# A change to a kernel

A Trainium2 kernel in raw Bass. Each change is traced through the code before it is run; then its result is given, and at the end why.

## The inputs

From the reference program:

~~~python
D_MODEL = 1024
BATCH = 1
SEQ = 512
DEPTH = 1
GRID_W = 64
CTX_LEN = 256
N_HEADS = 8
N_KV_HEADS = 2
HEAD_DIM = 64
GQA_GROUP = N_HEADS // N_KV_HEADS
ATT_WIDTH = N_HEADS * HEAD_DIM
KV_WIDTH = N_KV_HEADS * HEAD_DIM
CONV_WIDTH = D_MODEL - ATT_WIDTH
CONV_GROUPS = 8
CONV_K = 3
WINDOW = 128
BLOCK = 128
ROPE_THETA = 10000.0
N_EXPERTS = 16
EC_CAPACITY_FACTOR = 2
D_EXPERT = 1024
EPS = 1e-6
IN_WIDTH = ATT_WIDTH + 2 * KV_WIDTH + 3 * CONV_WIDTH
SPLIT_POINTS = [ATT_WIDTH, ATT_WIDTH + KV_WIDTH, ATT_WIDTH + 2 * KV_WIDTH,
                ATT_WIDTH + 2 * KV_WIDTH + CONV_WIDTH, ATT_WIDTH + 2 * KV_WIDTH + 2 * CONV_WIDTH]
DEPTH_2 = 2
N_MIXERS = 2
N_POOL_LAYERS = (DEPTH_2 + 1) // 2
N_MLA_LAYERS = DEPTH_2 // 2
POOL_WINDOWS = (2, 4, 8, 16)
N_POOL_GROUPS = len(POOL_WINDOWS)
POOL_GROUP = D_MODEL // N_POOL_GROUPS
N_HEADS_2 = D_MODEL // 128
QK_NOPE = 128
QK_ROPE = 64
QK_HEAD = QK_NOPE + QK_ROPE
V_HEAD = 128
Q_LORA = 3 * D_MODEL // 4
Q_BLOCK = 128
def setup_inputs(seed=0):
    out = dict(first_inputs(seed))
    for name, value in second_inputs(seed + 1).items():
        if name != "x":
            out[name + "_2"] = value
    return out
def setup_inputs(seed=0):
    import zlib
    import numpy as np
    out = dict(_drawn_inputs(seed))
    spreads = {}
    factors = {'ctx': 3.254,
     'b_ada': 4.1,
     'sink': 8.0,
     'g_ffn': 2.806,
     'mla_q_norm_2': 8.0,
     'mla_kv_norm_2': 7.184,
     'mla_q_head_norm_2': 8.0,
     'mla_k_head_norm_2': 8.0}
    for name, (base, spread) in spreads.items():
        noise = np.random.default_rng([zlib.crc32(name.encode()), seed]).standard_normal(out[name].shape)
        drawn = base * np.exp(spread * noise) if base else spread * noise
        out[name] = __import__('jax').numpy.asarray(drawn.astype(out[name].dtype))
    for name, factor in factors.items():
        out[name] = (out[name] * factor).astype(out[name].dtype)
    return out
~~~

## The kernel

This version passes the check below. Parts that the changes do not touch are left out, as marked.

~~~python
from contextlib import ExitStack
import numpy as np
import concourse.bass as bass
from concourse import mybir
F32 = mybir.dt.float32
F32R = mybir.dt.float32r
I32 = mybir.dt.int32
ALU = mybir.AluOpType
ACT = mybir.ActivationFunctionType
AX_X = mybir.AxisListType.X
P = 128
T = 512
C = 256
D = 1024
KD = D // P
H, HD = 8, 64
NB = T // P
# ... lines 18 to 29 left out
_names = [("c", KD), ("cctx", KD), ("b_ada", 48), ("g_mix", KD), ("g_ffn", KD), ("conv_w", 12), ("sink", H),
          ("ffn1a", KD), ("ffn2a", KD), ("ffn1b", KD), ("ffn2b", KD), ("mixa", KD), ("mixb", KD),
          ("pool_scale", KD), ("q_norm", KQ), ("kv_norm", KKV), ("qh_nope", 1), ("qh_rope", 1),
          ("kh_nope", 1), ("kh_rope", 1), ("g_final", KD)]
COL, NCOLS = {}, 0
for _n, _k in _names:
    COL[_n] = (NCOLS, _k)
    NCOLS += _k
_tables = [("ident", P), ("turn", P), ("lower", H), ("one_row", 15), ("two_rows", 14), ("slot", SLOTS), ("inv_freq", 1), ("rcount", 15)]
TAB, NTAB = {}, 0
for _n, _k in _tables:
    TAB[_n] = (NTAB, _k)
# ... lines 42 to 62 stand in the diff
        t[:, TAB[name][0]:TAB[name][0] + TAB[name][1]] = v
    put("ident", np.eye(P))
    turn = np.zeros((P, P), np.float32)
    for g in range(0, P, 64):
        for d in range(32):
# ... lines 68 to 70 left out
    put("lower", np.repeat((np.arange(P) < 64)[:, None], H, 1))
    one, two = np.zeros((P, 15), np.float32), np.zeros((P, 14), np.float32)
# ... lines 73 to 76 left out
    put("slot", np.arange(1, SLOTS + 1))
    inv = (np.float32(1) / np.power(np.float32(10000), np.arange(0, 64, 2, dtype=np.float32) / np.float32(64))).astype(np.float32)
    bits = inv.view(np.int32).copy()
    bits[[5, 27]] -= 2
    put("inv_freq", np.tile(bits.view(np.float32), 4)[:, None])
    put("rcount", 1.0 / np.arange(1, 16, dtype=np.float32))
    i, j = np.arange(P)[:, None], np.arange(P)[None, :]
    zero = np.zeros((P, P), np.float32)
    ahead, behind = np.where(j >= i, 0, MASKED), np.where(j <= i, 0, MASKED)
    window = np.concatenate([zero, zero, ahead, zero, behind, zero, zero, zero, behind], 1).astype(np.float32)
    causal = np.concatenate([zero, zero, zero, np.where(j <= i, 0, MASKED)], 1).astype(np.float32)
    inv16 = (np.float32(10000.0) ** (-np.arange(16, dtype=np.float32) / np.float32(16))).astype(np.float32)
    tok = np.arange(T)
    ang = np.concatenate([(tok // 64).astype(np.float32)[:, None] * inv16, (tok % 64).astype(np.float32)[:, None] * inv16], -1)
    rope = np.concatenate([np.tile(np.cos(ang).T, (4, 1)), np.tile(np.sin(ang).T, (4, 1))], 1).astype(np.float32)
    select = np.zeros((MH, MH + MH // 2, P), np.float32)
# ... lines 93 to 96 left out
def build(nc, A, out):
    st = ExitStack()
    with st:
        def sem(name):
            return st.enter_context(nc.semaphore(name))
        base = 16512
        def place(name, shape, dt, at):
            return nc.alloc_sbuf_tensor_at(name, shape, dt, offset=base + at)
        def up(n):
            return (n + 31) // 32 * 32
        KB = 1024
        TILE = T * 4
        X0, HH, HL, G = 0, 16 * KB, 32 * KB, 48 * KB
# ... lines 110 to 113 left out
        CO = TM + 11 * TILE
        x = place("x", [P, KD, T], F32, X0)
        hH = place("hH", [P, KD, T], F32R, HH)
# ... lines 117 to 128 left out
        tabs = place("tabs", [P, NTAB], F32, CO + up(NCOLS * 4))
# ... lines 130 to 134 left out
        stat = place("stat", [P, 64], F32, c2 + 544 + 256 + 96)
# ... lines 136 to 158 left out
        catH, catL = hH, hL
        ring = place("ring", [P, 2 * RING, 1024], F32, G + 24 * KB)
        xt = place("xt", [P, NB, D], F32, G)
# ... lines 162 to 164 left out
        xs = place("xs", [P, D], F32, G + 16 * KB)
# ... lines 166 to 172 left out
        yH = place("yH", [P, D], F32R, G + 16 * KB)
        yL = place("yL", [P, D], F32R, TM)
# ... lines 175 to 183 left out
        top = place("top", [E, 8, 8], F32, TM + 4 * TILE + 512)
        wr = place("wr", [P, KD, E], F32, c2 + 1408)
        wr_gain = place("wr_gain", [P, KD, E], F32, c2 + 1920)
        wr_shift = place("wr_shift", [P, KD, E], F32, c2 + 2432)
        shift_row = place("shift_row", [P, E], F32, c2 + 2944)
# ... lines 189 to 198 stand in the diff
        nL = place("nL", [P, KD, T], F32R, G + 34 * KB)
        oH, oL = nH, nL
        qn = place("qn", [P, MH, T], F32, G + 50 * KB)
        qr = place("qr", [P, 4, T], F32, G + 66 * KB)
        pT2 = [place("pT2a", [P, NB, T], F32, G + 74 * KB), place("pT2b", [P, NB, T], F32, TM)]
# ... lines 204 to 212 left out
        V2 = place("V2", [P, NB, D], F32, HL)
# ... lines 214 to 220 left out
        pb = [pair[i // 2][:, 512 * (i % 2):512 * (i % 2) + 512] for i in range(8)]
        def col(name, k=0):
            return cols[:, COL[name][0] + k:COL[name][0] + k + 1]
        def tab(name, n=None):
            a, k = TAB[name]
            return tabs[:, a:a + (n or k)]
# ... lines 227 to 238 left out
        strip_hi, strip_lo, strip_used = sem("strip_hi"), sem("strip_lo"), sem("strip_used")
        out_taken = sem("out_taken")
        sq_done, ssq_done, norm_summed = sem("sq_done"), sem("ssq_done"), sem("norm_summed")
        std_done, rstd_done = sem("std_done"), sem("rstd_done")
        x_normed, rstd_both = sem("x_normed"), sem("rstd_both")
        h_raw, h_hi, h_lo = sem("h_raw"), sem("h_hi"), sem("h_lo")
# ... lines 245 to 260 left out
        spare_landed = [sem(f"spare_landed{i}") for i in range(SPARE)]
        pick_ready, pickg_ready, pg_turned, pgT_ready = sem("pick_ready"), sem("pickg_ready"), sem("pg_turned"), sem("pgT_ready")
        gathered, xs_act, xs_dve, xs_turned = sem("gathered"), sem("xs_act"), sem("xs_dve"), sem("xs_turned")
        xsT_act, xsT_dve, sil_done, hid_done = sem("xsT_act"), sem("xsT_dve"), sem("sil_done"), sem("hid_done")
        hid_turned, hidT_act, hidT_dve = sem("hid_turned"), sem("hidT_act"), sem("hidT_dve")
# ... lines 266 to 273 stand in the diff
        k_made, keyed, v_made, valued = sem("k_made"), sem("keyed"), sem("v_made"), sem("valued")
        qsum_copied, qsum_turned, qstat_step, qstat_std, scale_ready = sem("qsum_copied"), sem("qsum_turned"), sem("qstat_step"), sem("qstat_std"), sem("scale_ready")
        out_stored = sem("out_stored")
        W_IN, W_OUT, FFN1A = 0, 18, 26
        NFFN = 2 * KF + 2 * KD
        POOL = FFN1A + NFFN
        FFN2A = POOL + 4
# ... lines 281 to 298 left out
        T_MQ = T_MIN + 9
        T_MOUT = T_MQ + 12
        T_FFN2B = T_MOUT + KD
        NX, NCTX, NH2, NFIN, N1A, NMA, N2A, N1B, NMB, NKL, NQL, N2B = range(12)
        KT = [KD] * 9 + [KKV, KQ, KD]
        WID = [T, C] + [T] * 10
# ... lines 305 to 337 left out
        def count(it, before, per, n):
# ... lines 339 to 343 left out
        POOL_BANKS = ((1, 3, 4, 5), (0, 2, 6, 7))
        POOL_STRIP = (2, 3, 1, 0)
        SEQ = [2, 3, 4, 0, 1] + list(range(5, 18))
        K_AT, V_AT, Q_AT = 3, 4, {0: 0, 1: 1, 2: 2, 5: 3}
        ROT_AT = {2: 0, 3: 1, 4: 2, 5: 3, 6: 4}
        ROT_Q = [0, 1, 2, None, 3]
# ... lines 350 to 375 left out
        def _(sp):
            sp.dma_start(cols[:, :], A["cols"]).then_inc(cols_loaded, 16)
            def ada(a):
# ... lines 379 to 385 left out
                sp.dma_start(ada_tile(a), A["w_ada"][k * P:k * P + P, b * 1024:b * 1024 + 1024]).then_inc(ada_ready(a)[0], 16)
            def strip(n, src, it=None):
                if n >= STAGE:
                    sp.wait_ge(strip_lo, shifted(n - STAGE + 1, it))
                sp.dma_start(stage[:, n % STAGE, 0:width[n]], src).then_inc(strip_landed[n % STAGE], 16)
# ... lines 391 to 403 left out
            for a in range(16):
# ... lines 405 to 409 left out
                if a == 11:
                    sp.dma_start(tabs[:, :], A["tabs"][:, 0:NTAB]).then_inc(tabs_loaded, 16)
            strip(W_IN, A["w_in"][SEQ[0]])
            strip(W_IN + 1, A["w_in"][SEQ[1]])
            sp.dma_start(ctx[:, :, :], A["ctx"].rearrange("p (k t) -> p k t", k=KD)).then_inc(ctx_loaded, 16)
# ... lines 415 to 418 left out
            sp.dma_start(rope[:, :, :], A["rope"].rearrange("p (k t) -> p k t", k=2)).then_inc(rope_loaded, 16)
            sp.dma_start(wr[:, :, :], A["w_router"].rearrange("p (k e) -> p k e", k=KD)).then_inc(wr_loaded, 16)
            sp.wait_ge(mod_summed, 2)
            sp.dma_start(window[:, :], A["window"][:, 0:C + 3 * P]).then_inc(window_loaded, 16)
            sp.dma_start(window_first[:, :], A["window"][:, C + 3 * P:2 * C + 5 * P]).then_inc(window_loaded, 16)
# ... lines 424 to 428 left out
            def gate_tile(j):
                if j >= 2:
                    sp.wait_ge(ada_added, 24 + j - 1)
                sp.dma_start(gate_w[:, j % 2, :], A["w_ada"][j * P:j * P + P, 5 * 1024:6 * 1024]).then_inc(gate_landed[j % 2], 16)
# ... lines 433 to 445 left out
            def experts(d, it, slot):
                w = 2 * slot
                sp.dma_start(ring[:, w:w + 2, :], A["experts"][it, d].rearrange("p (e f) -> p e f", e=2)).then_inc(exp_landed[slot], 16)
            def spare_tile(i):
                sp.dma_start(spare[i][:, :, :], A["experts"][0, RING + i].rearrange("p (e f) -> p e f", e=2)).then_inc(spare_landed[i], 16)
# ... lines 451 to 458 left out
            sp.wait_ge(strip_used, FFN1A)
# ... lines 460 to 479 left out
                experts(d, PAIRS - 1, slot_of(d))
            sp.wait_ge(exp_used, LAST + 16)
            ffn_tiles(FFN1A, 0, None)
            ffn(FFN1A, 0, start=1)
# ... lines 484 to 490 stand in the diff
                strip(M_IN + n, A["mla_in"][LAT_ORDER[n]])
                if n == 4:
                    sp.wait_ge(strip_used, M_IN)
                    sp.dma_start(posi[:, :], A["positions"]).then_inc(pos_loaded, 16)
                    sp.dma_start(select[:, :, :], A["select"].rearrange("h (k p) -> h k p", p=P)).then_inc(select_loaded, 16)
            for n in range(2):
                strip(M_K + n, A["kv_up"][n])
            for n in range(12):
                strip(M_Q + n, A["q_up"][Q_ORDER[n]])
            for n in range(2):
                strip(M_V + n, A["kv_up"][2 + n])
            sp.wait_ge(h_lo, LO0[N2B])
            sp.dma_start(cmask[:, :], A["causal"]).then_inc(mask_loaded, 16)
            for n in range(8):
                strip(M_OUT + n, A["mla_out"][n])
# ... lines 506 to 509 left out
            sp.wait_ge(out_stored, 16 * KD)
        @block.gpsimd
        def _(pool):
            pool.memset(ones[:, :], 1.0).then_inc(ones_set, 1)
            pool.memset(eps[:, :], EPS).then_inc(ones_set, 1)
# ... lines 515 to 522 stand in the diff
        @block.scalar
        def _(act):
            def hi(n, it=None):
                if n >= N_STRIPS:
                    return
                landed = 16 * (n // STAGE + 1)
                act.wait_ge(strip_landed[n % STAGE], shifted(landed, it, 16))
                if FFN1A <= n < FFN1A + 2:
                    act.wait_ge(exp_used, LAST + 18)
                elif FFN1A + 2 <= n < FFN1A + 4 and it is None:
                    act.wait_ge(strip_used, FFN1A)
                elif n >= 2:
                    act.wait_ge(strip_used, shifted(n - 1, it))
                act.activation(halves(n)[0], stage[:, n % STAGE, 0:width[n]], ACT.Copy).then_inc(strip_hi, 1)
            def square(q, k, src):
                if SS0[q] + k >= 2:
                    act.wait_ge(ssq_done, SS0[q] + (k if k >= 2 else 0))
                act.activation(sq[:, (SQ0[q] + k) % 2, 0:WID[q]], src, ACT.Square).then_inc(sq_done, 1)
            def root(q, features, at=6):
# ... lines 542 to 545 left out
                act.activation(std[:, 0:WID[q]], pb[at][:, 0:WID[q]], ACT.Sqrt, bias=eps[:, 0:1], scale=1.0 / features)\
                   .then_inc(std_done, 1)
            def norm_hi(q, dst, shift=None):
                for k in range(KT[q]):
                    act.wait_ge(h_raw, RAW0[q] + k + 1)
                    src = hraw[:, (RAW0[q] + k) % 2, 0:WID[q]]
                    if shift is None:
                        ins = act.activation(dst[:, k, :], src, ACT.Copy)
                    else:
                        ins = act.activation(dst[:, k, :], src, ACT.Identity, bias=mod[:, shift + k:shift + k + 1])
                    ins.then_inc(h_hi, 1)
            def prepare(q, k, src, gain, it=None):
                g = k if it is None else it * 2 + k
                act.wait_ge(ssq_done, shifted(SS0[q] + k, it, 2) if k or it is not None else SS0[q])
                act.activation(sq[:, (SQ0[q] + k) % 2, :], src[:, g, :], ACT.Square).then_inc(sq_done, 1)
                a = COL[gain][0]
                scale = cols[:, a + k:a + k + 1] if it is None else cols[:, bass.ds(it * 2 + (a + k), 1)]
                dst = (nH if q == NQL else hH)[:, g, :]
                act.activation(dst, src[:, g, :], ACT.Copy, scale=scale).then_inc(h_hi, 1)
            def ffn(n0, t0, f, q):
                def inner(tile, it):
# ... lines 567 to 570 left out
                    act.activation(dst, gf[:, tile % 2, :], ACT.Copy).then_inc(g_hi, 1)
# ... lines 572 to 590 left out
                def added(m, it):
# ... lines 592 to 594 left out
                    else:
                        act.wait_ge(ssq_done, shifted(SS0[q1] + m, it, 2) if m or it is not None else SS0[q1])
                        src = x[:, m, :] if it is None else x[:, it * 2 + m, :]
                        act.activation(sq[:, (SQ0[q1] + m) % 2, :], src, ACT.Square).then_inc(sq_done, 1)
# ... lines 599 to 619 left out
            for half in range(2):
                act.activation(mod_row[:, half * 512:(half + 1) * 512], pb[half][0:2, :], ACT.Copy).then_inc(mod_rowed, 1)
# ... lines 622 to 624 left out
            for half in range(2, 4):
                act.activation(mod_row[:, half * 512:(half + 1) * 512], pb[half][0:2, :], ACT.Copy).then_inc(mod_rowed, 1)
            act.wait_ge(mod_ready, 2)
            act.wait_ge(gain_ready, 4)
            for k in range(KD):
                act.wait_ge(xn_done, k + 1)
                act.activation(hH[:, k, :], xn(k), ACT.Identity, bias=mod[:, k:k + 1], scale=gain1[:, k:k + 1]).then_inc(h_hi, 1)
# ... lines 632 to 634 left out
            def copy_out(s):
                if not by_copy(s):
                    return
                act.wait_ge(strip_used, s + 1)
                act.wait_ge(out_taken, s)
                ps = pb[bank(s)][:, :]
# ... lines 641 to 655 left out
            act.wait_ge(strip_used, 18)
            for k in range(4):
                act.wait_ge(out_taken, 9 + 3 * k)
                act.activation(catH[:, 4 + k, :], conv[:, k, :], ACT.Copy).then_inc(cat_hi, 1)
# ... lines 660 to 665 left out
            def att_turned(u):
# ... lines 667 to 670 left out
                if len(kv_tiles[n]) == 5:
                    act.activation(PT[:, j, 4, a * P:(a + 1) * P], pb[5][:, 0:P], ACT.Copy).then_inc(pt_fifth, 1)
                act.activation(PT[:, j, 0:4, a * P:(a + 1) * P],
                               pb[4 + 2 * (u % 2)][:, :].rearrange("p (k q) -> p k q", k=4), ACT.Copy).then_inc(pt_act, 1)
# ... lines 675 to 694 left out
            def token_out(k):
                act.wait_ge(x_turned, k + 1)
                act.activation(xt[:, :, k * P:(k + 1) * P], pb[4 + 2 * (k % 2)][:, :].rearrange("p (i f) -> p i f", i=NB), ACT.Copy)\
                   .then_inc(xt_ready, 1)
# ... lines 699 to 707 left out
            act.activation(stat[:, 16:20], pb[7][:, 0:NB], ACT.Sqrt, bias=eps[:, 0:1], scale=1.0 / D).then_inc(std_done, 1)
# ... lines 709 to 714 left out
            def tokens_out(it, p):
                act.wait_ge(gathered, count(it, p, 2, 1))
                act.activation(xs[:, 0:512], pb[6][:, :], ACT.Copy).then_inc(xs_act, 1)
            def tokens_turned(it, p):
                act.wait_ge(xs_turned, count(it, p, 2, 1))
                for k in range(4):
                    ins = act.activation(xsT[:, k, :], pb[2][:, k * P:(k + 1) * P], ACT.Identity, bias=mod[:, 24 + k:25 + k],
                                         scale=gain1[:, 16 + k:17 + k])
                ins.then_inc(xsT_act, 1)
            def silu(it, p):
                act.wait_ge(exp_used, count(it, p, 24, 16))
                for half in range(2):
                    act.activation(sil[:, half * 512:(half + 1) * 512], pb[half][:, :], ACT.Silu).then_inc(sil_done, 1)
            def hidden_turned(it, p):
                act.wait_ge(hid_turned, count(it, p, 2, 1))
                act.activation(hidT[:, 0:4, :], pb[0][:, :].rearrange("p (k s) -> p k s", k=4), ACT.Copy).then_inc(hidT_act, 1)
            def slot_gates(it, p):
                act.wait_ge(pg_turned, count(it, p, 1, 1))
                act.activation(pickgT[:, :], pb[6][:, :], ACT.Copy, accum_out=slot_gate).then_inc(pgT_ready, 1)
            def expert_out(it, p):
                act.wait_ge(exp_used, count(it, p, 24, 24))
                act.wait_ge(pgT_ready, count(it, p, 1, 1))
                for half in range(2):
                    act.activation(yH[:, half * 512:(half + 1) * 512], pb[4 + half][:, :], ACT.Copy, scale=slot_gate).then_inc(y_high, 1)
# ... lines 739 to 750 left out
            hi(FFN1A)
            hi(FFN1A + 1)
# ... lines 753 to 755 left out
            for k in range(KD):
                act.wait_ge(x_added, (PAIRS - 1) * KD + k + 1)
                act.activation(hH[:, k, :], x[:, k, :], ACT.Copy, scale=both_gains[:, k:k + 1]).then_inc(h_hi, 1)
                act.activation(squares[:, k, :], x[:, k, :], ACT.Square).then_inc(sq_done, 1)
                if k == 3:
                    hi(FFN1A + 2)
                if k == 5:
                    hi(FFN1A + 3)
            act.activation(stat[:, 24:25], eps[:, 0:1], ACT.Sqrt)
            hi(FFN1A + 4)
            act.wait_ge(norm_summed, NFIN + 1)
            act.activation(stat[:, 0:4], pb[7][:, 0:NB], ACT.Sqrt, bias=eps[:, 0:1], scale=1.0 / D).then_inc(std_done, 1)
            act.wait_ge(both_step, 2)
            act.activation(stat[:, 12:16], stat[:, 8:12], ACT.Sqrt, bias=eps[:, 0:1], scale=1.0 / D).then_inc(std_done, 1)
            ffn(*ffns[0])
            hi(POOL + 2)
# ... lines 772 to 790 stand in the diff
                hi(M_IN + j + 2)
                if j == 0:
                    root(NMB, D)
                act.wait_ge(out_taken, T_MIN + j + 1)
                if j < KKV:
# ... lines 796 to 803 left out
                if j >= 5:
                    prepare(NQL, j - 5, lat, "q_norm")
            for k in (4, 5):
                prepare(NQL, k, lat, "q_norm")
            def head_square(n, src):
# ... lines 809 to 812 left out
                act.activation(sq[:, n % 2, :], src, ACT.Square).then_inc(hq_sq, 1)
            def key_out(h):
# ... lines 815 to 817 left out
                else:
                    act.wait_ge(strip_used, M_K + g + 1)
                head_square(1 + h, pb[K_BANKS[g][m]][:, :])
                act.activation(kn[:, h, :], pb[K_BANKS[g][m]][:, :], ACT.Copy).then_inc(keyed, 1)
            def value_out(r):
# ... lines 823 to 825 left out
                else:
                    act.wait_ge(strip_used, M_V + g + 1)
                act.activation(V2[:, i, 512 * g:512 * g + 512], pb[V_BANKS[i]][:, :], ACT.Copy).then_inc(valued, 1)
            def qsum_out(group):
                act.wait_ge(hq_summed, (15, 21)[group])
                act.activation(qsum[group][:, :], pb[4 + group][0:4, :], ACT.Copy).then_inc(qsum_copied, 1)
# ... lines 832 to 871 left out
            def turn_out(u):
# ... lines 873 to 876 left out
                act.activation(pT2[h % 2][:, 0:b + 1, b * P:(b + 1) * P],
                               pb[2 + u % 2][:, 0:(b + 1) * P].rearrange("p (k q) -> p k q", q=P), ACT.Copy).then_inc(pt_act, 1)
            def head_out(h):
                act.wait_ge(pv_done, NB + h + 1)
                act.activation(oH[:, h, :], pb[4 + h % 2][:, :], ACT.Copy).then_inc(att_hi, 1)
# ... lines 882 to 893 left out
        def _(pe):
# ... lines 895 to 899 left out
            def weights(n, c, w=P):
                high, low = halves(n)
# ... lines 902 to 909 left out
            def whole(n, tile, kt, high, low, lows_of=None, heads_of=None):
# ... lines 911 to 918 left out
                mm.then_inc(strip_used, 1)
# ... lines 920 to 949 left out
            for s in range(2):
                feature(s, 6)
                feature(s, 7).then_inc(strip_used, 1)
            norm_sum(NCTX)
            for s in range(2, 18):
# ... lines 955 to 963 left out
                mm.then_inc(strip_used, 1)
                if s in ROT_AT:
                    r = ROT_AT[s]
                    src = kT[:, 0:T] if r == K_AT else qT[:, ROT_Q[r], :]
# ... lines 968 to 970 left out
                    pe.matmul(pb[4 + r % 2][:, :], tab("turn"), src, start=True, stop=True).then_inc(turned, 1)
# ... lines 972 to 1081 left out
            def gather(it, p):
                pe.wait_ge(pick_ready, count(it, p, 1, 1))
# ... lines 1084 to 1088 left out
            def turn_tokens(it, p):
                for half, copied in enumerate((xs_act, xs_dve)):
                    pe.wait_ge(copied, count(it, p, 1, 1))
# ... lines 1092 to 1095 left out
            def scatter(it, p, k):
                if k == 0:
                    pe.wait_ge(one_hot, count(it, p, 1, 1))
                if k % 4 == 0:
                    pe.wait_ge(y_low, count(it, p, 2, 1 + k // 4))
                if k >= 2:
                    pe.wait_ge(x_added, count(it, p, KD, k - 1))
                pe.matmul(pb[7 - k % 2][:, :], yH[:, k * P:(k + 1) * P], pickT[:, :], start=True, stop=False)
                pe.matmul(pb[7 - k % 2][:, :], yL[:, k * P:(k + 1) * P], pickT[:, :], start=False, stop=True).then_inc(scattered, 1)
            def weights_of(it, p, d):
# ... lines 1106 to 1113 left out
                pe.wait_ge(exp_landed[slot], count(it, p, 32, 16 * loads))
                return ring[:, 2 * slot:2 * slot + 2, :]
            def gate_up(it, p):
                for k in range(KD):
                    if k == 0:
                        pe.wait_ge(xsT_act, count(it, p, 1, 1))
                        pe.wait_ge(xsT_dve, count(it, p, 1, 1))
# ... lines 1121 to 1132 left out
            def turn_hidden(it, p):
                for half in range(2):
                    pe.wait_ge(hid_done, count(it, p, 2, half + 1))
# ... lines 1136 to 1139 left out
            def down(it, p):
                for k in range(8):
                    if k == 0:
                        pe.wait_ge(hidT_act, count(it, p, 1, 1))
                    if k == 4:
                        pe.wait_ge(hidT_dve, count(it, p, 1, 1))
# ... lines 1146 to 1152 left out
                    if k == 5:
                        pe.wait_ge(pickg_ready, count(it, p, 1, 1))
# ... lines 1155 to 1160 left out
            with pe.Fori(0, PAIRS - 1) as i:
# ... lines 1162 to 1166 left out
                pe.wait_ge(x_added, count(i, 0, KD, KD))
# ... lines 1168 to 1172 left out
            for k in range(KD):
                pe.wait_ge(h_lo, LO0[NFIN] + k + 1)
                for part in range(2):
                    mm = three(pb[bank(T_FFN1A) + part][:, :], weights(FFN1A + part, k * P), (hH[:, k, :], hL[:, k, :]), k == 0, k == KD - 1)
                    if k == KD - 1:
                        mm.then_inc(strip_used, 1)
# ... lines 1179 to 1195 left out
            def ffn(n0, t0, f, q):
                lows = LO0[q]
                def inner(tile, it, waits):
                    for part in range(2):
# ... lines 1200 to 1209 left out
                        mm.then_inc(strip_used, 1)
                def outer(m, it):
                    t = t0 + KF + m
                    for half in range(2):
# ... lines 1214 to 1221 left out
                        mm.then_inc(strip_used, 1)
# ... lines 1223 to 1235 left out
            def token_product(g):
                half = g // 2
                high, low = (w[:, (POOL + g) % 2, 0:4 * P].rearrange("p (m k c) -> p m k c", m=2, k=2) for w in (wH, wL))
                pe.wait_ge(strip_lo, POOL + g + 1)
                if g == 2:
                    pe.wait_ge(out_taken, T_POOL)
                for i in range(NB):
                    if g == 2 and i == 3:
                        pe.wait_ge(std_done, NMA + 1)
                    for k in range(2):
                        if i == 0:
                            pe.wait_ge(h_lo, LO0[NMA] + 2 * g + k + 1)
                        lhs = (hH[:, 2 * g + k, i * P:(i + 1) * P], hL[:, 2 * g + k, i * P:(i + 1) * P])
                        mm = three(pb[POOL_BANKS[half][i]][:, 256 * (g % 2):256 * (g % 2) + 256], lhs,
                                   (high[:, :, k, :], low[:, :, k, :]), k == 0, k == 1)
                mm.then_inc(strip_used, 1)
            def token_norm():
                pe.wait_ge(ssq_done, SS0[NMA] + KT[NMA] + 1)
                for i in range(NB):
                    mm = pe.matmul(pb[7][:, i:i + 1], ssq[:, i * P:(i + 1) * P], ones[:, 0:1], start=True, stop=True)
                mm.then_inc(norm_summed, 1)
            def window_mean(m):
# ... lines 1258 to 1278 stand in the diff
            token_norm()
            token_product(2)
            token_product(3)
            for m in range(KD):
# ... lines 1283 to 1285 left out
            for j in range(9):
                whole(M_IN + j, T_MIN + j, KD, hH, hL, lows_of=LO0[NMB] if j == 0 else None)
# ... lines 1288 to 1291 left out
            def turn(r, src):
# ... lines 1293 to 1300 left out
                pe.matmul(pb[7 - r % 2][:, :], tab("turn"), src, start=True, stop=True).then_inc(turned, 1)
# ... lines 1302 to 1324 left out
            def keys_of(g, m):
# ... lines 1326 to 1340 left out
                mm.then_inc(k_made if m < 3 else strip_used, 1)
            def queries(s):
# ... lines 1343 to 1355 left out
                mm.then_inc(strip_used, 1)
            def values_of(g, i):
# ... lines 1358 to 1368 left out
                mm.then_inc(v_made if i < 3 else strip_used, 1)
# ... lines 1370 to 1449 left out
        def _(dve):
            def lo(n, it=None):
                if n >= N_STRIPS:
                    return
                dve.wait_ge(strip_hi, shifted(n + 1, it))
                w = width[n]
                high, low = halves(n)
                dve.tensor_tensor(low, stage[:, n % STAGE, 0:w], high, ALU.subtract).then_inc(strip_lo, 1)
# ... lines 1458 to 1461 left out
            def add(q, k, it=None, src=None):
                dve.wait_ge(sq_done, shifted(SQ0[q] + k + 1, it, 2))
                dve.wait_ge(ssq_done, shifted(SS0[q] + k + 1, it, 2))
                w = WID[q]
                dve.tensor_tensor(ssq[:, 0:w], ssq[:, 0:w], sq[:, (SQ0[q] + k) % 2, 0:w] if src is None else src, ALU.add).then_inc(ssq_done, 1)
# ... lines 1467 to 1488 left out
            def lowered(q, k, src, gain, it=None):
                g = k if it is None else it * 2 + k
                a = COL[gain][0]
                scale = cols[:, a + k:a + k + 1] if it is None else cols[:, bass.ds(it * 2 + (a + k), 1)]
                high, low = (nH, nL) if q == NQL else (hH, hL)
# ... lines 1494 to 1574 left out
            for s in range(2, 18):
# ... lines 1576 to 1578 left out
                ps = pb[bank(s)][:, :]
# ... lines 1580 to 1661 left out
            def residual(n0, t0, q, gain, after=None):
                clear(q)
                for s in range(KD):
# ... lines 1665 to 1667 left out
                    ps = pb[bank(t0 + s)][:, :]
# ... lines 1669 to 1753 left out
            def tokens_out(it, p):
                dve.wait_ge(gathered, count(it, p, 2, 2))
                dve.tensor_copy(xs[:, 512:1024], pb[7][:, :]).then_inc(xs_dve, 1)
            def tokens_turned(it, p):
                dve.wait_ge(xs_turned, count(it, p, 2, 2))
# ... lines 1759 to 1762 left out
            def hidden(it, p):
                for half in range(2):
                    dve.wait_ge(sil_done, count(it, p, 2, half + 1))
                    c = half * 512
                    dve.tensor_tensor(hid[:, c:c + 512], sil[:, c:c + 512], pb[2 + half][:, :], ALU.mult).then_inc(hid_done, 1)
            def hidden_turned(it, p):
                dve.wait_ge(hid_turned, count(it, p, 2, 2))
                dve.tensor_copy(hidT[:, 4:8, :], pb[1][:, :].rearrange("p (k s) -> p k s", k=4)).then_inc(hidT_dve, 1)
            def expert_out(it, p):
                for half in range(2):
                    dve.wait_ge(y_high, count(it, p, 2, half + 1))
                    at = slice(half * 512, half * 512 + 512)
                    dve.scalar_tensor_tensor(out=yL[:, at], in0=pb[4 + half][:, :], scalar=slot_gate, in1=yH[:, at],
                                             op0=ALU.mult, op1=ALU.subtract).then_inc(y_low, 1)
                for k in range(KD):
                    dve.wait_ge(scattered, count(it, p, KD, k + 1))
# ... lines 1779 to 1785 left out
            def one_hots(it, p):
                dve.wait_ge(pgT_ready, count(it, p, 1, 1))
# ... lines 1788 to 1791 left out
            with dve.Fori(0, PAIRS - 1) as i:
                dve.wait_ge(gathered, count(i, 0, 2, 2))
# ... lines 1794 to 1806 left out
            def both(k):
                dve.wait_ge(h_hi, HI0[NFIN] + k + 1)
                dve.scalar_tensor_tensor(out=hL[:, k, :], in0=x[:, k, :], scalar=both_gains[:, k:k + 1], in1=hH[:, k, :],
                                         op0=ALU.mult, op1=ALU.subtract).then_inc(h_lo, 1)
# ... lines 1811 to 1850 left out
            def ffn(n0, t0, f, q):
                def inner(tile, it):
                    dve.wait_ge(strip_used, shifted(n0 + 2 * tile + 2, it))
# ... lines 1854 to 1862 left out
                    dve.tensor_tensor(gL[:, g, :], gf[:, s, :], gH[:, g, :], ALU.subtract).then_inc(g_lo, 1)
# ... lines 1864 to 1892 left out
                def outer(m, it):
                    dve.wait_ge(strip_used, shifted(d0 + 2 * m + 2, it))
# ... lines 1895 to 1901 left out
                def down(e, it):
                    lo(d0 + e + 2, it)
                    lo(d0 + e + 3, it)
                    outer(e // 2, it)
                    lo(d0 + e + 4, it)
                    lo(d0 + e + 5, it)
                    outer(e // 2 + 1, it)
                with dve.Fori(0, KD // 2 - 1) as i:
                    down(0, i)
                down(2 * KD - 4, None)
            ffn(*ffns[0])
            lo(POOL + 2)
            lo(POOL + 3)
# ... lines 1915 to 1940 stand in the diff
            rest = 2 * np.pi - 6.28125
            second = float(np.float32(np.floor(rest * 2 ** 20) / 2 ** 20))
            third = float(np.float32(rest - second))
            magic = 1.5 * 2.0 ** 23
            def angles_turns():
# ... lines 1946 to 1950 left out
                dve.tensor_scalar(turns[:, :], ang[:, :], float(1 / (2 * np.pi)), magic, ALU.mult, ALU.add).then_inc(angle, 1)
                dve.wait_ge(angle, 3)
                dve.tensor_scalar(turns[:, :], turns[:, :], -magic, None, ALU.add).then_inc(angle, 1)
            def angles_rest():
# ... lines 1955 to 1959 left out
                pi = float(np.nextafter(np.float32(np.pi), np.float32(0)))
# ... lines 1961 to 1965 left out
                dve.tensor_scalar(turns[:, :], turns[:, :], -1.0, float(np.float32(np.pi / 2)), ALU.mult, ALU.add).then_inc(angle, 1)
            k_gain = stat[:, 56:57]
            for j in range(9):
                s = LAT_ORDER[j]
                lo(M_IN + j + 2)
# ... lines 1971 to 1974 left out
                dve.wait_ge(strip_used, M_IN + j + 1)
# ... lines 1976 to 1980 left out
                if j == 3:
                    angles_rest()
                    dve.wait_ge(out_taken, T_MIN + 3)
                    dve.tensor_scalar(krope[:, :], lat[:, 8, :], col("kh_rope"), None, ALU.mult).then_inc(gained, 1)
                    dve.tensor_tensor(k_gain, col("qh_nope"), col("kh_nope"), ALU.mult).then_inc(gained, 1)
# ... lines 1986 to 1995 left out
            def head_scale(h):
                dve.wait_ge(spread, h + 1)
                ps = pb[6 + h % 2]
# ... lines 1999 to 2001 left out
                dve.tensor_tensor(kr[part, h, :], krope[part, :], ps[part, :], ALU.mult).then_inc(hq_out, 1)
# ... lines 2003 to 2026 left out
            for s in range(12):
# ... lines 2028 to 2031 left out
                dve.wait_ge(strip_used, M_Q + s + 1)
                ps = pb[bank(T_MQ + s)][:, :]
                if s in Q_ROPE:
                    dve.tensor_scalar(qr[:, Q_ROPE[s], :], ps, col("qh_rope"), None, ALU.mult).then_inc(out_taken, 1)
                else:
                    dve.tensor_copy(qn[:, Q_NOPE[s], :], ps).then_inc(out_taken, 1)
# ... lines 2038 to 2071 left out
            for u in range(MH * NB + LAG + 3):
# ... lines 2073 to 2079 left out
                if head_at(u - LAG - 3) is not None:
                    h = head_at(u - LAG - 3)
                    dve.wait_ge(att_hi, NB + h + 1)
                    dve.tensor_tensor(oL[:, h, :], pb[4 + h % 2][:, :], oH[:, h, :], ALU.subtract).then_inc(att_lo, 1)
            residual(M_OUT, T_MOUT, N2B, lambda m: ones[:, 0:1], "ffn2b")
            ffn(*ffns[3])
def kernel(**inputs):
# ... lines 2087 to 2133 left out
    tabs, window, causal, rope, select = shape_tables()
# ... lines 2135 to 2168 left out
~~~

## The check

Each version is built for the chip and then run in the instruction-level simulator with its race detector on. The run must end, and the outputs must be finite and agree with the reference within bounds. A version can fail by a data race, a semaphore race, a deadlock, NaN or inf, wrong values, a read of memory that it has not written, or a refusal by the build. The simulator fills memory that was never written with NaN and refuses most reads of bytes that still belong to an earlier tile. The race detector takes semaphore waits and drains, with what follows from them, as order. Queue order serves between TensorE's matmuls and transposes, except in the row-tile case below; on another engine it does not order a compute instruction's write after an earlier compute instruction's read, whatever the distance. It also counts as data races, when nothing orders them, two engines on one PSUM bank and 32-partition quadrant, reads included; two matmuls from different row tiles of one tiling mode into one bank and quadrant; and two Pool instructions in which different Q7 cores both read or both write the same 16 partitions, the cores being counted from each operand's start partition. A wait on an engine's compute instruction covers its earlier compute instructions. Most reads of SBUF or PSUM bytes last written under another tensor's name are refused, padding included.

## Change 1, to the kernel above

~~~diff
--- before.py
+++ after.py
@@ -42,21 +42,16 @@
     NTAB += _k
 WINDOWS = (2, 4, 8, 16)
 EDGE = 16
-BAND_FIRST, BAND_REST, BAND_BEFORE, BAND_LOW = 0, 4 * P, 8 * P, 8 * P + 4 * EDGE
-NBAND = 8 * P + 8 * EDGE
+SPAN = P + EDGE
+NBAND = 8 * SPAN
 def window_means():
-    i, j = np.arange(P)[:, None], np.arange(P)[None, :]
-    first, rest, before, low = [], [], [], []
+    i, j = np.arange(P)[:, None], np.arange(SPAN)[None, :]
+    tables = []
     for w in WINDOWS:
         inside = (i <= j) & (j < i + w)
-        count = np.minimum(np.arange(P) + 1, w).astype(np.float32)
-        whole = (inside / count - (i == j)).astype(np.float32)
-        high = (whole.view(np.int32) & np.int32(-4096)).view(np.float32)
-        first.append(high)
-        low.append((whole - high)[:, 0:EDGE])
-        rest.append((inside / np.float32(w) - (i == j)).astype(np.float32))
-        before.append((((j + P) < i + w) / np.float32(w)).astype(np.float32)[:, 0:EDGE])
-    return np.concatenate(first + rest + before + low, 1).astype(np.float32)
+        for count in (np.minimum(np.arange(SPAN) + 1, w).astype(np.float32), np.float32(w)):
+            tables.append((inside / count - (i == j)).astype(np.float32))
+    return np.concatenate(tables, 1).astype(np.float32)
 def shape_tables():
     t = np.zeros((P, NTAB), np.float32)
     def put(name, v):
@@ -189,10 +184,10 @@
         assert base + c2 + 3008 <= 229368
         gH = place("gH", [P, KF, T], F32R, G)
         gL = place("gL", [P, KF, T], F32R, G + KF * TILE)
-        tokH = place("tokH", [P, NB, D], F32R, G)
-        tokL = place("tokL", [P, NB, D], F32R, G + 16 * KB)
-        band_raw = place("band_raw", [P, NBAND], F32, G + 32 * KB)
-        band = place("band", [P, NBAND], F32R, G + 37 * KB)
+        tok = place("tok", [P, NB, D], F32, G)
+        band = place("band", [P, NBAND], F32, G + 37 * KB)
+        zero = place("zero", [1, P + T], F32R, G + 42 * KB)
+        squares2 = place("squares2", [P, KD, T], F32, G + 56 * KB)
         lat = place("lat", [P, 9, T], F32, G)
         kr = place("kr", [P, MH, T], F32, G)
         nH = place("nH", [P, KD, T], F32R, G + 18 * KB)
@@ -266,8 +261,8 @@
         y_high, y_low, scattered, x_added = sem("y_high"), sem("y_low"), sem("scattered"), sem("x_added")
         one_hot = sem("one_hot")
         final_added, both_step, both_spread = sem("final_added"), sem("both_step"), sem("both_spread")
-        band_loaded, band_ready = sem("band_loaded"), sem("band_ready")
-        tok_hi, tok_lo, pooled = sem("tok_hi"), sem("tok_lo"), sem("pooled")
+        band_loaded, zero_set = sem("band_loaded"), sem("zero_set")
+        tok_act, tok_dve, pooled = sem("tok_act"), sem("tok_dve"), sem("pooled")
         pos_loaded, mask_loaded, angle, sines = sem("pos_loaded"), sem("mask_loaded"), sem("angle"), sem("sines")
         hq_sq, hq_summed, hq_std, hq_rstd, hq_out = sem("hq_sq"), sem("hq_summed"), sem("hq_std"), sem("hq_rstd"), sem("hq_out")
         kr_cleared, gained, select_loaded, spread = sem("kr_cleared"), sem("gained"), sem("select_loaded"), sem("spread")
@@ -484,7 +479,7 @@
             for n in range(4):
                 strip(POOL + n, A["pool_w"][POOL_STRIP[n]])
             sp.wait_ge(strip_used, POOL)
-            sp.dma_start(band_raw[:, :], A["tabs"][:, NTAB:NTAB + NBAND]).then_inc(band_loaded, 16)
+            sp.dma_start(band[:, :], A["tabs"][:, NTAB:NTAB + NBAND]).then_inc(band_loaded, 16)
             ffn(FFN2A, 1)
             ffn(FFN1B, 2)
             for n in range(9):
@@ -515,8 +510,6 @@
             pool.wait_ge(mod_summed, 2)
             pool.memset(kZ[64:128, 0, :], 0.0).then_inc(kz_cleared, 1)
             pool.memset(kZ[0:64, 1, :], 0.0).then_inc(kz_cleared, 1)
-            pool.wait_ge(band_loaded, 16)
-            pool.tensor_copy(band[:, :], band_raw[:, :]).then_inc(band_ready, 1)
             pool.wait_ge(h_lo, LO0[N2B])
             pool.wait_ge(sq_done, SQ0[N2B])
             pool.memset(kr[:, :, :], 0.0).then_inc(kr_cleared, 1)
@@ -772,19 +765,21 @@
             hi(POOL + 3)
             act.wait_ge(norm_summed, NMA + 1)
             act.activation(stat[:, 0:NB], pb[7][:, 0:NB], ACT.Sqrt, bias=eps[:, 0:1], scale=1.0 / D).then_inc(std_done, 1)
-            def token_hi(half):
+            def token_out(half):
                 act.wait_ge(strip_used, POOL + 2 * half + 2)
                 act.wait_ge(rstd_done, NMA + 1)
-                for i in range(NB):
-                    act.activation(tokH[:, i, 512 * half:512 * half + 512], pb[POOL_BANKS[half][i]][:, :], ACT.Copy,
-                                   scale=stat[:, NB + i:NB + i + 1]).then_inc(tok_hi, 1)
-            token_hi(0)
+                for i in range(2):
+                    act.activation(tok[:, i, 512 * half:512 * half + 512], pb[POOL_BANKS[half][i]][:, :], ACT.Copy,
+                                   scale=stat[:, NB + i:NB + i + 1]).then_inc(tok_act, 1)
+            token_out(0)
             hi(POOL + 4)
-            token_hi(1)
-            hi(POOL + 5)
+            token_out(1)
             for m in range(KD):
                 act.wait_ge(out_taken, T_POOL + m + 1)
-                prepare(N2A, m, x, "ffn2a")
+                act.activation(hH[:, m, :], x[:, m, :], ACT.Copy, scale=col("ffn2a", m)).then_inc(h_hi, 1)
+                act.activation(squares2[:, m, :], x[:, m, :], ACT.Square).then_inc(sq_done, 1)
+                if m == 2:
+                    hi(POOL + 5)
             ffn(*ffns[1])
             ffn(*ffns[2])
             for j in range(9):
@@ -1258,21 +1253,15 @@
                 g, half = m // 2, m // 4
                 ps = pb[POOL_BANKS[half][m % 4]]
                 if m % 4 == 0:
-                    pe.wait_ge(band_ready, 1)
-                    pe.wait_ge(tok_lo, NB * (half + 1))
-                before = band[:, BAND_BEFORE + EDGE * g:BAND_BEFORE + EDGE * (g + 1)]
+                    pe.wait_ge(band_loaded, 16)
+                    pe.wait_ge(zero_set, 1)
+                    pe.wait_ge(tok_act, 2 * (half + 1))
+                    pe.wait_ge(tok_dve, 2 * (half + 1))
+                pe.matmul(ps[:, :], zero[:, 0:P], zero[:, P:P + T], start=True, stop=False)
                 for i in range(NB):
-                    c = (BAND_REST if i else BAND_FIRST) + P * g
-                    high, low = tokH[:, i, m * P:(m + 1) * P], tokL[:, i, m * P:(m + 1) * P]
-                    pe.matmul(ps[:, i * P:(i + 1) * P], high, band[:, c:c + P], start=True, stop=False)
-                    pe.matmul(ps[:, i * P:(i + 1) * P], low, band[:, c:c + P], start=False, stop=False)
-                    edge = ps[:, i * P:i * P + EDGE]
-                    if i == 0:
-                        c = BAND_LOW + EDGE * g
-                        mm = pe.matmul(edge, high, band[:, c:c + EDGE], start=False, stop=True)
-                    else:
-                        pe.matmul(edge, tokH[:, i - 1, m * P:(m + 1) * P], before, start=False, stop=False)
-                        mm = pe.matmul(edge, tokL[:, i - 1, m * P:(m + 1) * P], before, start=False, stop=True)
+                    n = SPAN if i < NB - 1 else P
+                    c = SPAN * (2 * g + min(i, 1))
+                    mm = pe.matmul(ps[:, i * P:i * P + n], tok[:, i, m * P:(m + 1) * P], band[:, c:c + n], start=False, stop=(i == NB - 1))
                 mm.then_inc(pooled, 1)
             token_product(0)
             token_product(1)
@@ -1915,26 +1904,26 @@
             dve.wait_ge(std_done, NMA + 1)
             dve.reciprocal(stat[:, NB:2 * NB], stat[:, 0:NB]).then_inc(rstd_done, 1)
             clear(N2A)
-            def token_lo(half):
+            def token_out(half):
+                dve.wait_ge(strip_used, POOL + 2 * half + 2)
                 dve.wait_ge(rstd_done, NMA + 1)
-                for i in range(NB):
-                    dve.wait_ge(tok_hi, NB * half + i + 1)
-                    dve.scalar_tensor_tensor(out=tokL[:, i, 512 * half:512 * half + 512], in0=pb[POOL_BANKS[half][i]][:, :],
-                                             scalar=stat[:, NB + i:NB + i + 1], in1=tokH[:, i, 512 * half:512 * half + 512],
-                                             op0=ALU.mult, op1=ALU.subtract).then_inc(tok_lo, 1)
-            token_lo(0)
+                for i in range(2, NB):
+                    dve.tensor_scalar(tok[:, i, 512 * half:512 * half + 512], pb[POOL_BANKS[half][i]][:, :], stat[:, NB + i:NB + i + 1], None,
+                                      ALU.mult).then_inc(tok_dve, 1)
+            token_out(0)
             lo(POOL + 4)
-            token_lo(1)
-            lo(POOL + 5)
+            token_out(1)
             for m in range(KD):
                 dve.wait_ge(pooled, m + 1)
                 dve.scalar_tensor_tensor(out=x[:, m, :], in0=pb[POOL_BANKS[m // 4][m % 4]][:, :], scalar=col("pool_scale", m),
                                          in1=x[:, m, :], op0=ALU.mult, op1=ALU.add).then_inc(out_taken, 1)
                 if m:
-                    add(N2A, m - 1)
                     lowered(N2A, m - 1, x, "ffn2a")
-            add(N2A, KD - 1)
+                if m == 3:
+                    lo(POOL + 5)
             lowered(N2A, KD - 1, x, "ffn2a")
+            for k in range(KD):
+                add(N2A, k, src=squares2[:, k, :])
             ffn(*ffns[1])
             ffn(*ffns[2])
             whole_turn = float(np.float32(6.28125))
~~~

### Trace

1. The diff in order.
- Tables: `BAND_*` give way to `SPAN = P + EDGE` = 144 and `NBAND = 8 * SPAN` = 1152. `window_means` makes eight tables of 144 columns.
- Places: `tokH`, `tokL`, `band_raw` and the F32R `band` go. In come F32 `tok` at G, F32 `band` at G+37 KB, F32R `zero` [1, 640] at G+42 KB, and `squares2` at G+56 KB.
- Semaphores: `band_ready`, `tok_hi`, `tok_lo` go. `zero_set`, `tok_act`, `tok_dve` come.
- SP: the band DMA lands in `band` directly.
- Pool: the wait on `band_loaded` and the copy into `band` go.
- ACT: `token_out` takes i = 0, 1. The `prepare(N2A, ...)` call becomes a Copy into `hH` and a Square into `squares2`. `hi(POOL + 5)` moves to m == 2.
- PE: `window_mean` waits on the new semaphores, clears the bank by a zero matmul, then adds four band matmuls.
- DVE: `token_out` takes i = 2, 3. `lo(POOL + 5)` moves to m == 3, and the `add` calls follow the loop.

2. Table width. The old `NBAND` was 8·128 + 8·16 = 1152, and the new one is 8·144 = 1152. `window_means` concatenates 4 windows × 2 counts × 144 = 1152 columns. The DMA slice `A["tabs"][:, NTAB:NTAB + NBAND]` therefore matches `band`.

3. Band indices. `c = SPAN * (2 * g + min(i, 1))`. For m = 0, i = 0: g = 0, c = 0, n = 144. For m = 0, i = 1: c = 144. For m = 7, i = 3: g = 3, c = 144·7 = 1008, n = 128, end 1136. Output columns for i = 2 are 256..399, and for i = 3 they are 384..511. All lie inside one 512-column bank.

4. Band values. With j up to 143, `inside` is i <= j < i + w. For j >= 128 this selects the tail tokens of the block feeding the next block's first outputs. The first table's count at j >= 128 is w, and the diagonal is absent because i < 128. The arithmetic of the overlap is consistent.

5. Placement of the new tensors. `tok` takes 4·1024·4 = 16 KB, G to G+16 KB. `band` takes 4608 bytes, G+37 KB to G+41.5 KB. `zero` takes 640·4 = 2560 bytes, G+42 KB to G+44.5 KB. `squares2` takes 16 KB, G+56 KB to G+72 KB. These do not overlap each other. What else of the neighbouring code lives at G+56 KB is partly left out; `qn` and `qr` there belong to a later layer.

6. Does the direct DMA into `band` race with earlier users of G+37 KB? It follows `sp.wait_ge(strip_used, POOL)`, so the PE work of the first FFNs is over. The PE consumer now has `pe.wait_ge(band_loaded, 16)`, the full increment of one DMA, which by the Trainium skill's DMA page is the value at which all data has landed. No fault appears in the printed lines.

7. Token copies, half 0. ACT reads banks 1 and 3, DVE reads banks 4 and 5. Half 1: ACT reads 0 and 2, DVE 6 and 7. No bank is shared by the two engines. Each side waits `strip_used` >= POOL + 2·half + 2 and `rstd_done` >= NMA + 1, which covers the products and the reciprocal. For half 1, bank 7 is also the norm bank, and PE waits `std_done` before i == 3, so ACT's root has read it.

8. Counts for those copies. ACT increments `tok_act` twice per half, DVE `tok_dve` twice per half. PE waits for 2 at m = 0 and for 4 at m = 4. These can be met. Within that stretch `hi(POOL + 4)` waits `strip_used` >= POOL + 3, given by `token_product(2)`, which does not wait on the new copies. `lo(POOL + 4)` then follows. That stretch makes progress.

9. The zero matmul: `pe.matmul(ps[:, :], zero[:, 0:P], zero[:, P:P + T], start=True, stop=False)`. Contraction over one partition, 128 output rows, 512 columns. It sets up the whole bank as a first matmul, and the band matmuls with `start=False` then add, overlaps included, as the Trainium skill's PSUM page describes for `first_mm`. Its operand is `zero`, so the question is who writes `zero` and who raises `zero_set`.

10. Search for the writer. The Pool program is printed from `ones` and `eps` through the hunk, which keeps `kZ` and `kr` memsets and adds nothing. The ACT hunk adds `tok`, `hH` and `squares2` writes only. The DVE hunk adds `tok` writes and moved calls only. SP adds no DMA into `zero`.

11. Could a left-out line do it? `zero_set` and the placed tensor `zero` are new names in this diff, and lines outside the hunks are unchanged from a passing kernel that did not create either through the printed declarations. Could a hunk itself be missing? The header offsets: 484→479 is −5, 515→510 is −5, 8→6 lines gives −7, 772→765 is −7, 19→21 gives −5, 1258→1253 is −5, 21→15 gives −11, 1915→1904 is −11. Every shift is accounted for by the shown hunks. The local array `zero` in `shape_tables` is a NumPy name and writes nothing on chip.

12. Consequence at m = 0. PE passes `band_loaded` at 16, then reaches `pe.wait_ge(zero_set, 1)` with the semaphore at 0 and no instruction that increments it. PE stops before reading `zero`, so the unwritten bytes are never touched. `pooled` stays 0, DVE stops at `dve.wait_ge(pooled, 1)`, and ACT at `act.wait_ge(out_taken, T_POOL + 1)`. SP later stalls on strip reuse.

13. Remaining place: the late `add` calls. They read `squares2[:, k, :]` after waiting `sq_done` for SQ0 + k + 1, raised by ACT's Square. `hi(POOL + 5)` at m == 2 needs `out_taken` T_POOL + 3, which DVE gives before `lo(POOL + 5)` at m == 3, so there is no cycle there. All of this lies after the stalled wait.

14. Weighing. The unmet `zero_set` wait is certain on every schedule and comes before the read of unwritten `zero`. Nothing printed ahead of it shows a race or an illegal operand. The forecast is a hang at PE's `zero_set` wait.

Verdict before the run: it deadlocks (chance of passing: 3 in 100).

### Result

The version deadlocked.

~~~text
DeadlockException: Deadlock detected!
simulate(): machine quiescent with 23 timeline(s) still parked — deadlock:
  core 0 I-1043: parked on SemWait { wait: SyncWait { sync_type: semaphore, id: 142, ant_name: Some("h_lo"), wait_mode: sem_ge_imm, wait_value: Some(64), wait_reg: None }, receive_overhead_ns: 8 }
  core 0 I-1768: parked on SemWait { wait: SyncWait { sync_type: semaphore, id: 132, ant_name: Some("out_taken"), wait_mode: sem_ge_imm, wait_value: Some(57), wait_reg: None }, receive_overhead_ns: 8 }
  core 0 I-5122: parked on SemWait { wait: SyncWait { sync_type: semaphore, id: 227, ant_name: Some("zero_set"), wait_mode: sem_ge_imm, wait_value: Some(1), wait_reg: None }, receive_overhead_ns: 12 }
  core 0 I-715: parked on SemWait { wait: SyncWait { sync_type: semaphore, id: 130, ant_name: Some("strip_lo"), wait_mode: sem_ge_reg, wait_value: None, wait_reg: Some("SP_tmp_712") }, receive_overhead_ns: 0 }
  core 0 I-9068: parked on SemWait { wait: SyncWait { sync_type: semaphore, id: 230, ant_name: Some("pooled"), wait_mode: sem_ge_imm, wait_value: Some(1), wait_reg: None }, receive_overhead_ns: 7 }
[cut]
~~~

## Trying a fix

Step 12 holds: I-5122 is PE parked on `zero_set` at 1, I-9068 is DVE on `pooled` at 1. As step 10 found, nothing writes `zero` or raises `zero_set`. A repair must do both, after the FFN has released those bytes. A float32r product of the loaded `band` with 0.0 supplies this.

~~~diff
--- before.py
+++ after.py
@@ -1905,4 +1905,6 @@
             dve.reciprocal(stat[:, NB:2 * NB], stat[:, 0:NB]).then_inc(rstd_done, 1)
             clear(N2A)
+            dve.wait_ge(band_loaded, 16)
+            dve.tensor_scalar(zero[:, :], band[0:1, 0:P + T], 0.0, None, ALU.mult).then_inc(zero_set, 1)
             def token_out(half):
                 dve.wait_ge(strip_used, POOL + 2 * half + 2)
~~~

DVE fills all 640 elements of `zero` from finite table values and raises `zero_set` to the 1 that PE awaits. `band_loaded` at 16 also orders the write after SP's wait for `strip_used` at POOL, and nothing that the band DMA needs waits on this line. The remaining risks are an unprinted tenant of G+42 KB or G+56 KB, the float32r zero matmul ahead of float32 ones, and faults behind the stall. Chance of passing: 77 in 100.

The patched version passed the check.

The run confirms that the written operand and the raised semaphore end the deadlock, with no race or wrong value behind it; the patched version was not run on a chip. The patch cures the fault and keeps the whole change. It adds one order that the copies themselves do not need: DVE's `token_out` now also waits behind the band DMA. Pool's program, where the change took out a wait on `band_loaded` and a copy, is another place for the write.

## Why change 1 failed

The rule comes from the code and the message: a wait for 1 on a semaphore that nothing increments never passes. Before the change, PE waited for `band_ready`, which Pool's `tensor_copy` raised, and each 128-column block opened with a `start=True` matmul on `tokH`, so no zero operand was needed.

A chip would hang too. The Trainium skill's page on debugging hangs lists unsatisfiable semaphore waits as a usual cause (not run).

The trace in hindsight. The forecast was right. Step 10 decided it: a search of Pool, ACT, DVE and SP found no writer of `zero` and no increment of `zero_set`. Step 11 recounted the hunk headers, and they agree with the diff. This rules out, up to the last hunk, a hidden hunk that adds a producer without removing as many lines; it does not rule out a replacement of equal length. The steps that decide the case, 10 and 12, hold.

Step 6 rested partly on left-out lines about users of the area, and step 5 left the neighbours at G+56 KB open. The failing run never reached the band matmuls or the late `add` calls. The patched version keeps those lines and passed, which settles the doubts of steps 5 and 6 and bears out steps 4, 9 and 13 for the check.

To carry over. When a change adds a semaphore and a constant operand, find the instruction that writes the operand and raises the semaphore before reading the consumer. If some lines are left out, hunk header offsets can show whether an unseen hunk changed the number of lines, as an added producer would.
